# A change to a kernel

A Trainium2 kernel in Tile. Each change is traced through the code before it is run; then its result is given, and at the end why.

## The inputs

From the reference program:

~~~python
D_MODEL = 1024
BATCH = 1
SEQ = 256
DEPTH = 2
GRID_W = 64
CTX_LEN = 256
BRANCH_WIDTH = 512
N_BRANCH = 3
LRU_WIDTH = BRANCH_WIDTH
LRU_BLOCKS = 8
LRU_BLOCK = LRU_WIDTH // LRU_BLOCKS
LRU_C = 8.0
CONV_W = 4
CONV_LEFT = 2
HG_HEADS = 4
HG_DK = 128
HG_DV = BRANCH_WIDTH // HG_HEADS
HG_QK = HG_HEADS * HG_DK
HG_WIDTH = HG_HEADS * HG_DV
HG_CHUNK = 64
NA_HEADS = 8
NA_DH = BRANCH_WIDTH // NA_HEADS
NA_WIDTH = NA_HEADS * NA_DH
WIN_R = 8
WIN_C = 16
ROPE_BASE = 10000.0
MASK_VALUE = -1e30
D_FF = 4 * D_MODEL
EPS = 1e-6
PROJ_SIZES = (LRU_WIDTH, LRU_WIDTH, HG_QK, 2 * HG_QK, HG_WIDTH, HG_WIDTH, 3 * NA_WIDTH, N_BRANCH * D_MODEL)
D_IN = sum(PROJ_SIZES)
kernel_name = 'hybrid_rglru_hgrn2_natten_dit_block'
F32 = jnp.float32
_drawn_inputs = setup_inputs
def setup_inputs(seed: int = 0) -> dict:
    key = jax.random.key(seed)
    ks = jax.random.split(key, 26)
    def nrm(k, shape, s):
        return jax.random.normal(k, shape, F32) * s
    a0 = jax.random.uniform(ks[15], (DEPTH, 2, LRU_WIDTH), F32, 0.9, 0.999)
    root = a0 ** (1.0 / LRU_C)
    lru_lambda = jnp.log(root) - jnp.log1p(-root)
    return {
        'x': nrm(ks[0], (BATCH, SEQ, D_MODEL), 1.0),
        'c': nrm(ks[1], (BATCH, D_MODEL), 1.0),
        'ctx': nrm(ks[2], (BATCH, CTX_LEN, D_MODEL), 1.0),
        'c_ctx': nrm(ks[3], (D_MODEL,), 1.0),
        'ada_w': nrm(ks[4], (DEPTH, D_MODEL, 6 * D_MODEL), 0.5 * D_MODEL ** -0.5),
        'ada_b': nrm(ks[5], (DEPTH, 6 * D_MODEL), 0.02),
        'norm1_g': 1.0 + nrm(ks[6], (DEPTH, D_MODEL), 0.02),
        'norm2_g': 1.0 + nrm(ks[7], (DEPTH, D_MODEL), 0.02),
        'w_in': nrm(ks[8], (DEPTH, D_MODEL, D_IN), D_MODEL ** -0.5),
        'conv_w': nrm(ks[9], (DEPTH, CONV_W, LRU_WIDTH), CONV_W ** -0.5),
        'conv_b': nrm(ks[10], (DEPTH, LRU_WIDTH), 0.02),
        'lru_wa': nrm(ks[11], (DEPTH, 2, LRU_BLOCKS, LRU_BLOCK, LRU_BLOCK), LRU_BLOCK ** -0.5),
        'lru_ba': nrm(ks[12], (DEPTH, 2, LRU_WIDTH), 0.02),
        'lru_wx': nrm(ks[13], (DEPTH, 2, LRU_BLOCKS, LRU_BLOCK, LRU_BLOCK), LRU_BLOCK ** -0.5),
        'lru_bx': nrm(ks[14], (DEPTH, 2, LRU_WIDTH), 0.02),
        'lru_lambda': lru_lambda,
        'hg_lb_logits': nrm(ks[16], (2, DEPTH, HG_QK), 0.1),
        'hg_norm_g': 1.0 + nrm(ks[17], (DEPTH, HG_DV), 0.02),
        'na_q_norm_g': 1.0 + nrm(ks[18], (DEPTH, NA_DH), 0.02),
        'na_k_norm_g': 1.0 + nrm(ks[19], (DEPTH, NA_DH), 0.02),
        'na_rpb': nrm(ks[20], (DEPTH, NA_HEADS, 2 * WIN_R - 1, 2 * WIN_C - 1), 0.1),
        'w_branch': nrm(ks[21], (DEPTH, N_BRANCH, BRANCH_WIDTH, D_MODEL), BRANCH_WIDTH ** -0.5),
        'w_out': nrm(ks[22], (DEPTH, D_MODEL, D_MODEL), D_MODEL ** -0.5),
        'ffn_w1': nrm(ks[23], (DEPTH, D_MODEL, D_FF), D_MODEL ** -0.5),
        'ffn_w2': nrm(ks[24], (DEPTH, D_FF, D_MODEL), D_FF ** -0.5),
    }
def setup_inputs(seed=0):
    import zlib
    import numpy as np
    out = dict(_drawn_inputs(seed))
    spreads = {}
    factors = {'norm1_g': 4.786,
     'norm2_g': 4.712,
     'lru_ba': 30.378,
     'lru_bx': 22.491,
     'hg_lb_logits': 64.0,
     'hg_norm_g': 64.0,
     'na_q_norm_g': 24.288,
     'na_k_norm_g': 23.277,
     'na_rpb': 36.054,
     'conv_b': 2.839}
    for name, (base, spread) in spreads.items():
        noise = np.random.default_rng([zlib.crc32(name.encode()), seed]).standard_normal(out[name].shape)
        drawn = base * np.exp(spread * noise) if base else spread * noise
        out[name] = __import__('jax').numpy.asarray(drawn.astype(out[name].dtype))
    for name, factor in factors.items():
        out[name] = (out[name] * factor).astype(out[name].dtype)
    return out
~~~

## The kernel

This version passes the check below. Parts that the changes do not touch are left out, as marked.

~~~python
from collections import deque
from contextlib import ExitStack
import numpy as np
import concourse.bass as bass
import concourse.tile as tile
from concourse import mybir
from concourse._compat import with_exitstack
F32 = mybir.dt.float32
F32R = mybir.dt.float32r
U8 = mybir.dt.uint8
AF = mybir.ActivationFunctionType
ALU = mybir.AluOpType
AX = mybir.AxisListType
P = 128
D = 1024
KD = D // P
TL = 256
T2 = 512
DEPTH = 2
EPS = 1e-6
NPIECE = 148
NLEV = 7
BRANCH_ORDER = (1, 0, 2)
MIX_ORDER = ("ff", "fb", "hq", "tok0", "tok1", "aq", "ak", "og", "ax", "ag")
RATE = 1.0
PRM = {}
_o = 0
for _n, _w in (
    ("g1", 8), ("g2", 8), ("ada_b", 48), ("conv_w", 16), ("conv_b", 4), ("ba", 8), ("bx", 8),
    ("lam", 8), ("lbl", 16), ("hgg", 1), ("qg", 1), ("kg", 1),
):
    PRM[_n] = (_o, _w)
    _o += _w
NPRM = _o
def piece_index():
    idx, n = {}, 0
    def add(key):
        nonlocal n
        idx[key] = n
        n += 1
    for j in range(4):
# ... lines 42 to 52 left out
            add(("f1", q, i))
    for q in range(4):
        for d in range(8):
            add(("f2", q, d))
    assert n == NPIECE
    return idx
PIECE = piece_index()
class Piece:
    def __init__(self, keys, body, pre=None, post=None):
        self.keys, self.body, self.pre, self.post = keys, body, pre, post
class Lanes:
    def __init__(self):
        self.lanes, self.order, self.due = {}, deque(), 0.0
    def start(self, lane, steps):
        if lane not in self.lanes:
            self.lanes[lane] = deque()
            self.order.append(lane)
        self.lanes[lane].append(steps)
    def step(self, lane):
        q = self.lanes.get(lane)
        while q:
            try:
                next(q[0])
                return True
            except StopIteration:
                q.popleft()
        return False
    def tick(self, rate):
        self.due += rate
        while self.due >= 1.0:
            self.due -= 1.0
            for _ in range(len(self.order)):
                lane = self.order[0]
                self.order.rotate(-1)
                if self.step(lane):
                    break
    def flush(self, *lanes):
        for lane in lanes:
            while self.step(lane):
                pass
class State:
    pass
@with_exitstack
def hybrid_kernel(
    ctx: ExitStack, tc: tile.TileContext, xT, cT, wpack, ada0w, adaw, prm, lruw, biasd, consts, cs, gfr, masks, out
):
    nc = tc.nc
    ctx.enter_context(tc.manual_schedule(engines={mybir.EngineType.PE}))
    pool = lambda name, bufs=1, **kw: ctx.enter_context(tc.tile_pool(name=name, bufs=bufs, **kw))
    cpool = pool("const")
    wpool = pool("w")
    big = pool("big")
    ps = pool("ps", space=bass.MemoryType.PSUM)
    PSUM_BUFS = {"acc": 2, "H": 2, "A": 2, "AV": 1, "L": 1}
    def scr(name):
        return big.tile([P, T2], F32, tag="scr", name=name, bufs=6)
    def psum(tag, name):
        return ps.tile([P, T2], F32, tag=tag, name=name, bufs=PSUM_BUFS[tag])
    turn = [0]
    def acc4(name):
        turn[0] += 1
        return psum(("acc", "H")[turn[0] % 2], name)
    con = cpool.tile([P, 2, P], F32, name="con")
    sel = cpool.tile([P, 2], F32, name="sel")
    cst = cpool.tile([P, 2, 2, 64], F32, name="cst")
    gf = cpool.tile([P, 4, 64], F32, name="gf")
    ctab = cpool.tile([P, 2, 2, 2, 2, 64], F32, name="ctab")
    msk = cpool.tile([P, NLEV, P], U8, name="msk")
    cond = cpool.tile([P, KD, 2], F32, name="cond")
    cs32 = cpool.tile([P, KD, 32], F32, name="cs32")
    epst = cpool.tile([P, 2], F32, name="epst")
    bias = cpool.tile([P, 4, TL], F32, name="bias")
    pr = [cpool.tile([P, NPRM], F32, name=f"prm{l}") for l in range(DEPTH)]
    h = big.tile([P, KD, T2], F32, name="h")
    ident, ones = con[:, 0, :], con[:, 1, :]
    lbs, s8, hb, hg4, qg8 = [], [], [], [], []
    def par(l, nm):
        o, w = PRM[nm]
        return pr[l][:, o:o + w]
    def weights(l, key):
        cols = 2 * P if key[0] in ("tok0", "tok1", "proj") else P
        raw = wpool.tile([P, 1024], F32, tag="raw", name="raw", bufs=3)
        nc.sync.dma_start(out=raw, in_=wpack[l * NPIECE + PIECE[key]])
        lo = wpool.tile([P, 1024], F32R, tag="wlo", name="wlo", bufs=4)
        hi = wpool.tile([P, 1024], F32R, tag="whi", name="whi", bufs=4)
        split(hi, lo, raw)
        v = lambda t: t.rearrange("p (k c) -> p k c", c=cols)
        return v(hi), v(lo)
    def split(hi, lo, src, scale=None):
        if scale is None:
            nc.scalar.copy(hi, src)
            nc.vector.tensor_tensor(out=lo, in0=src, in1=hi.bitcast(F32), op=ALU.subtract)
        else:
            nc.scalar.mul(hi, src, scale)
            nc.vector.scalar_tensor_tensor(
                out=lo, in0=src, scalar=scale, in1=hi.bitcast(F32), op0=ALU.mult, op1=ALU.subtract
            )
    def mm3(dst, w, x, nk, c0, c1):
        (whi, wlo), (xhi, xlo) = w, x
        d = dst[:, c0:c1]
        run = 4 if c1 - c0 <= TL else 2
        for k in range(nk):
            nc.tensor.matmul(d, lhsT=whi[:, k, :], rhs=xhi[:, k, c0:c1], start=(k == 0), stop=False)
            nc.tensor.matmul(d, lhsT=whi[:, k, :], rhs=xlo[:, k, c0:c1], start=False, stop=False)
            nc.tensor.matmul(d, lhsT=wlo[:, k, :], rhs=xhi[:, k, c0:c1], start=False, stop=(k == nk - 1))
            if k % run == run - 1:
                yield
    def layer_scalars():
        lg = par(0, "lbl").rearrange("p (d l h) -> p d l h", d=2, l=DEPTH)
        mx = cpool.tile([P, 2, 4], F32, name="lbmx")
        nc.vector.tensor_max(mx, lg[:, :, 0, :], lg[:, :, 1, :])
        e = cpool.tile([P, 2, DEPTH, 4], F32, name="lbe")
        for l in range(DEPTH):
            nc.vector.tensor_sub(e[:, :, l, :], lg[:, :, l, :], mx)
        nc.scalar.activation(e, e, AF.Exp)
        sm = cpool.tile([P, 2, 4], F32, name="lbsm")
        nc.vector.tensor_add(sm, e[:, :, 0, :], e[:, :, 1, :])
        nc.vector.reciprocal(sm, sm)
        for l in range(DEPTH):
            nc.vector.tensor_mul(e[:, :, l, :], e[:, :, l, :], sm)
        cum = cpool.tile([P, 2, 4], F32, name="lbcum")
        for l in range(DEPTH):
            lb = cpool.tile([P, 2, 2, 4], F32, name=f"lb{l}")
# ... lines 176 to 181 left out
            nc.vector.tensor_scalar(out=lb[:, 0], in0=lb[:, 0], scalar1=0.5, scalar2=0.5, op0=ALU.mult, op1=ALU.add)
            lbs.append(lb)
        for l in range(DEPTH):
            lam = par(l, "lam")
            ab = cpool.tile([P, 8], F32, name=f"lab{l}")
            nc.vector.tensor_scalar_mul(ab, lam, -1.0)
            nc.vector.tensor_max(ab, ab, lam)
            y = cpool.tile([P, 8], F32, name=f"ly{l}")
            nc.scalar.activation(y, ab, AF.Exp, scale=-1.0)
            z = cpool.tile([P, 8], F32, name=f"lz{l}")
# ... lines 192 to 194 left out
            z2 = cpool.tile([P, 8], F32, name=f"lz2{l}")
            nc.vector.tensor_mul(z2, z, z)
            q = cpool.tile([P, 8], F32, name=f"lq{l}")
# ... lines 198 to 204 left out
            s = cpool.tile([P, 2, 8], F32, name=f"s8{l}")
            nc.vector.tensor_scalar_mul(s[:, 0], q, -4.0)
            nc.vector.tensor_scalar_mul(s[:, 1], q, 2.0)
            s8.append(s)
            b = cpool.tile([P, 2, 8], F32, name=f"hb{l}")
            nc.vector.tensor_scalar_mul(b[:, 0], par(l, "ba"), 0.5)
            nc.vector.tensor_scalar_mul(b[:, 1], par(l, "bx"), 0.5)
            hb.append(b)
            g4 = cpool.tile([P, 1], F32, name=f"hg4{l}")
            nc.vector.tensor_scalar_mul(g4, par(l, "hgg"), 0.25)
            hg4.append(g4)
            g8 = cpool.tile([P, 1], F32, name=f"qg8{l}")
            nc.vector.tensor_scalar_mul(g8, par(l, "qg"), 0.125)
            qg8.append(g8)
    def rope_tables(l):
        nc.gpsimd.dma_start(out=gf, in_=gfr[l])
        for i in range(4):
            if i % 2 == 0:
                nc.vector.tensor_scalar_mul(gf[:, i], gf[:, i], 0.125)
        for qk in range(2):
            for sc in range(2):
                g = gf[:, 2 * sc + qk, :]
                for hd in range(2):
                    for tt in range(2):
                        nc.vector.tensor_tensor(out=ctab[:, qk, sc, tt, hd, :], in0=cst[:, sc, tt, :], in1=g, op=ALU.mult)
    mod = [cpool.tile([P, 3, 2, 16], F32, name=f"mod{l}") for l in range(DEPTH)]
    def ada(l, third):
        pa = psum("AV", f"ada{l}{third}")
        for k in range(KD):
            for hf in range(2):
                raw = wpool.tile([P, 1024], F32, tag="raw", name="araw", bufs=3)
                nc.sync.dma_start(out=raw, in_=adaw[((l * 3 + third - 1) * KD + k) * 2 + hf])
                yield
                for g in range(2):
                    r0 = 32 * (2 * hf + g)
                    nc.tensor.matmul(
                        pa[r0:r0 + 32, :], lhsT=cs32[:, k, :], rhs=raw[:, g * 512:(g + 1) * 512],
                        start=(k == 0), stop=(k == KD - 1),
                    )
        sb = scr("adasb")
        nc.vector.tensor_copy(sb, pa)
        yield
        pt = psum("L", f"adat{l}{third}")
        for m in range(4):
            nc.tensor.transpose(pt[:, m * P:(m + 1) * P], sb[:, m * P:(m + 1) * P], ident)
        src = pt.rearrange("p (m g r) -> p m g r", m=4, g=4)
        bsl = par(l, "ada_b")[:, third * 16:(third + 1) * 16].rearrange("p (g m) -> p m g", m=4)
        for s in range(2):
            dst = mod[l][:, third, s, :].rearrange("p (g m) -> p m g", m=4)
            nc.vector.tensor_tensor(out=dst, in0=src[:, :, :, s], in1=bsl, op=ALU.add)
    def mods(l, section, s):
        return mod[l][:, section // 2, s, (section % 2) * 8:(section % 2) * 8 + 8]
    sacc = [None, None]
    def new_sums():
        t = scr("sums")
        sacc[0], sacc[1] = t[:, :TL], t[:, TL:]
    def square(d, s):
        sl = slice(s * TL, (s + 1) * TL)
        if d == 0:
            nc.scalar.activation(sacc[s], h[:, d, sl], AF.Square)
        else:
            sq = scr("sqt")
            nc.scalar.activation(sq[:, :TL], h[:, d, sl], AF.Square)
            nc.vector.tensor_add(sacc[s], sacc[s], sq[:, :TL])
    def rstd(s):
        p_ = psum("A", "nss")
        nc.tensor.matmul(p_[:, :TL], lhsT=ones, rhs=sacc[s], start=True, stop=True)
        r = scr("rstd")
        nc.scalar.activation(r[:, :TL], p_[:, :TL], AF.Sqrt, bias=epst[:, 0:1], scale=1.0 / D)
        nc.vector.reciprocal(r[:, :TL], r[:, :TL])
        return r
    def warm_sqrt():
        nc.scalar.activation(epst[:, 1:2], epst[:, 0:1], AF.Sqrt)
    def new_u():
        return big.tile([P, KD, T2], F32R, tag="xhi", name="xhi"), big.tile([P, KD, T2], F32R, tag="xlo", name="xlo")
    def norm_scale(l, s, nm, sc_section):
        return cpool.tile([P, 8], F32, name=f"A_{nm}{l}{s}")
    def modulated(u, r, a, b, k, s):
        hi, lo = u
        sl = slice(s * TL, (s + 1) * TL)
        t = scr("ut")[:, :TL]
        nc.vector.scalar_tensor_tensor(
            out=t, in0=h[:, k, sl], scalar=a[:, k:k + 1], in1=r[:, :TL], op0=ALU.mult, op1=ALU.mult
        )
        nc.scalar.activation(hi[:, k, sl], t, AF.Identity, bias=b[:, k:k + 1])
        nc.vector.scalar_tensor_tensor(
            out=lo[:, k, sl], in0=t, scalar=b[:, k:k + 1], in1=hi[:, k, sl].bitcast(F32), op0=ALU.add, op1=ALU.subtract
        )
    def normed(u, l, s, nm, sc_section, sh_section, delay):
        for _ in range(delay):
            yield
        r = rstd(s)
        a = norm_scale(l, s, nm, sc_section)
        nc.vector.scalar_tensor_tensor(
            out=a, in0=mods(l, sc_section, s), scalar=1.0, in1=par(l, nm), op0=ALU.add, op1=ALU.mult
        )
        for k in range(KD):
            modulated(u, r, a, mods(l, sh_section, s), k, s)
    def custom(t, off, dims):
        base = t if isinstance(t, bass.AP) else t[:]
        return bass.AP(tensor=base.tensor, offset=base.offset + off, ap=[list(base.ap[0])] + [list(x) for x in dims])
    def small_rstd(ss, n, rows, name, mp):
        v, r, t = (mp.tile([P, 16], F32, tag=f"{name}{i}", name=f"{name}{i}")[:, :rows] for i in range(3))
        nc.vector.tensor_scalar(out=v, in0=ss, scalar1=1.0 / n, scalar2=EPS, op0=ALU.mult, op1=ALU.add)
        nc.scalar.activation(r, v, AF.Sqrt)
        nc.vector.reciprocal(r, r)
        nc.vector.tensor_mul(t, r, r)
        nc.vector.tensor_mul(t, t, v)
        nc.vector.tensor_scalar(out=t, in0=t, scalar1=-0.5, scalar2=1.5, op0=ALU.mult, op1=ALU.add)
        nc.vector.tensor_mul(r, r, t)
        return r
    st = State()
    lanes = Lanes()
    def hgrn(l, j, TF, Q, vtok, sog, ys):
# ... lines 319 to 322 left out
        KK = hp.tile([P, 2, T2], F32, tag="KK", name="KK")
        QQ = hp.tile([P, 2, T2], F32, tag="QQ", name="QQ")
        At = hp.tile([P, 4, TL], F32, tag="At", name="At")
# ... lines 326 to 330 left out
        def bc(c):
            return bass.AP(tensor=c.tensor, offset=c.offset, ap=[list(c.ap[0]), [0, ns], [0, 2], [1, P]])
        def v4(p_):
            return p_[:, :Tq].rearrange("p (s a t) -> p s a t", a=2, t=P)
        def mixed(t, hh, c0, n):
            return custom(t, c0, [[2 * hh, n // (2 * hh)], [T2 + hh, 2], [1, hh]])
        def gather_k(lev):
            hh = 1 << lev
            km = scr("km")
            nc.vector.tensor_copy(custom(km, 0, [[2 * hh, Tq // (2 * hh)], [hh, 2], [1, hh]]), mixed(KK, hh, 0, Tq))
            return km
# ... lines 342 to 353 left out
        for lev in range(8):
# ... lines 355 to 378 left out
            if lev < 7:
# ... lines 380 to 382 left out
                else:
                    Tn = hp.tile([P, 2, nb], F32, tag=f"T{lev}", name=f"T{lev}")[:]
# ... lines 385 to 398 left out
        KT = scr("KT").rearrange("p (a b) -> p a b", b=P)
# ... lines 400 to 408 left out
        S0 = hp.tile([P, 2, P], F32, tag="S0", name="S0")
# ... lines 410 to 425 left out
        ss = hp.tile([P, 4], F32, tag="oss", name="oss")
# ... lines 427 to 440 left out
    def attention(l, j, qf, kf, vtok, ys):
# ... lines 442 to 444 left out
        for i, (f, T) in enumerate(((qf, Tq), (kf, T2))):
# ... lines 446 to 451 left out
            ss = mp.tile([P, 8], F32, tag=f"qss{i}", name="qss")
# ... lines 453 to 472 left out
        qT = mp.tile([P, T2], F32, tag="qT", name="qT")
# ... lines 474 to 478 left out
        kcT = mp.tile([P, TL], F32, tag="kcT", name="kcT")
        rot = mp.tile([P, 2, TL], F32, tag="rotT", name="rotT")
# ... lines 481 to 494 left out
        def score(hh, qt):
            hs = slice(64 * hh, 64 * hh + 64)
            sc = psum("A", "sc")
            s = mp.tile([P, T2], F32, tag="s", name="s", bufs=2)
            if qt < 2:
                qs = slice(qt * P, (qt + 1) * P)
                mx = mp.tile([P, 4], F32, tag="mx", name="mx", bufs=2)
# ... lines 502 to 516 left out
            else:
                mx = mp.tile([P, 2, 4], F32, tag="mxc", name="mxc", bufs=2)
# ... lines 519 to 537 left out
        PT = {}
        def turned(hh, qt, s):
# ... lines 540 to 542 left out
            if qt < 2:
                if qt == 0:
                    PT[hh] = mp.tile([P, 4, TL], F32, tag="PT", name="PT")
# ... lines 546 to 552 left out
        def applied(hh, qt):
            hs = slice(64 * hh, 64 * hh + 64)
            vs = slice(P + 64 * hh, P + 64 * hh + 64)
            if qt == 1:
                for c in range(4):
                    nc.tensor.matmul(po[hs, :TL], lhsT=vtok[:, c, vs], rhs=PT[hh][:, c, :], start=(c == 0), stop=(c == 3))
            elif qt == 2:
                for c in range(2):
                    nc.tensor.matmul(
                        po[hs, TL:], lhsT=vtok[:, 2 + c, vs], rhs=PT[hh, 2][:, c, :], start=(c == 0), stop=(c == 1)
                    )
# ... lines 564 to 574 left out
    def lru(l, j, xc, ge, gw, ys):
        Tq = T2 if l == 0 else TL
        mp = st.lp
        rr = mp.tile([P, 2, T2], F32, tag="lr", name="lr")
        tau = mp.tile([P, 2, T2], F32, tag="ltau", name="ltau")
        iis = [mp.tile([P, T2], F32, tag="li", name="li"), scr("li1")]
        for d in range(2):
# ... lines 582 to 590 left out
            nc.scalar.activation(rr[:, d], rr[:, d], AF.Exp, bias=s8[l][:, 0, c:c + 1], scale=s8[l][:, 0, c:c + 1])
            yield
        a = rr
        nc.scalar.activation(tau, tau, AF.Sqrt, scale=0.25)
# ... lines 595 to 616 left out
    def fin_forget(l, j, d, TF, p_):
        lb = lbs[l]
        nc.scalar.activation(TF[:, d], p_, AF.Tanh, scale=0.5)
        nc.vector.tensor_scalar(
            out=TF[:, d], in0=TF[:, d], scalar1=lb[:, 1, d, j:j + 1], scalar2=lb[:, 0, d, j:j + 1],
            op0=ALU.mult, op1=ALU.add,
        )
    def fin_query(Tq, Q, p_):
        nc.scalar.activation(Q[:, :Tq], p_[:, :Tq], AF.Tanh, scale=0.5)
        nc.vector.scalar_tensor_tensor(
            out=Q[:, :Tq], in0=Q[:, :Tq], scalar=1.0, in1=p_[:, :Tq], op0=ALU.add, op1=ALU.mult
        )
    def fin_outgate(l, Tq, sog, p_):
        nc.scalar.activation(sog[:, :Tq], p_[:, :Tq], AF.Tanh, scale=0.5)
        nc.vector.tensor_scalar(
            out=sog[:, :Tq], in0=sog[:, :Tq], scalar1=hg4[l], scalar2=hg4[l], op0=ALU.mult, op1=ALU.add
        )
    def fin_conv(l, j, xc, p_):
        cw = par(l, "conv_w")[:, 4 * j:4 * j + 4]
        nc.scalar.activation(xc, p_, AF.Identity, bias=par(l, "conv_b")[:, j:j + 1], scale=cw[:, 2:3])
        xv = xc.rearrange("p (s t) -> p s t", s=2)
        pv = p_.rearrange("p (s t) -> p s t", s=2)
        for tap, sh in ((0, -2), (1, -1), (3, 1)):
            a, b = max(0, -sh), TL - max(0, sh)
            nc.vector.scalar_tensor_tensor(
                out=xv[:, :, a:b], in0=pv[:, :, a + sh:b + sh], scalar=cw[:, tap:tap + 1], in1=xv[:, :, a:b],
                op0=ALU.mult, op1=ALU.add,
            )
    def fin_gelu(Tq, ge, p_):
        nc.scalar.activation(ge[:, :Tq], p_[:, :Tq], AF.Square)
        nc.vector.scalar_tensor_tensor(
            out=ge[:, :Tq], in0=ge[:, :Tq], scalar=1.0 / 0.044715, in1=p_[:, :Tq], op0=ALU.add, op1=ALU.mult
        )
        nc.scalar.activation(ge[:, :Tq], ge[:, :Tq], AF.Tanh, scale=0.044715 * float(np.sqrt(2.0 / np.pi)))
        nc.vector.scalar_tensor_tensor(
            out=ge[:, :Tq], in0=ge[:, :Tq], scalar=1.0, in1=p_[:, :Tq], op0=ALU.add, op1=ALU.mult
        )
    def open_mixers(l):
        T = T2 if l == 0 else TL
        st.es = ExitStack()
        yp = st.es.enter_context(tc.tile_pool(name=f"ys{l}", bufs=1))
        st.ys = yp.tile([P, 12, T], F32, tag="ys", name="ys")
        st.eh, st.ea = ExitStack(), ExitStack()
        st.hp = st.eh.enter_context(tc.tile_pool(name=f"mh{l}", bufs=1, reuse_waits="tile"))
    def open_mixers2(l):
        st.ap = st.ea.enter_context(tc.tile_pool(name=f"ma{l}", bufs=1, reuse_waits="tile", side="right"))
        st.lp = st.ea.enter_context(tc.tile_pool(name=f"ml{l}", bufs=1, reuse_waits="tile", side="right"))
    def mixer_pieces(l):
        T = T2 if l == 0 else TL
        out_pieces = []
        def simple(key, T, fin, pre=None, post=None):
            def body(ws):
                p_ = psum("acc", "p" + key[0])
                yield from mm3(p_, ws[0], st.u, KD, 0, T)
                fin(p_)
            out_pieces.append(Piece([(l, key)], body, pre, post))
        for j in range(4):
            m = State()
            def pre_f(j=j, m=m):
                if j == 0:
                    open_mixers(l)
                    rope_tables(l)
                lanes.flush("H")
                m.TF = st.hp.tile([P, 2, T2], F32, tag="TF", name="TF")
                m.Q = st.hp.tile([P, T2], F32, tag="Q", name="Q")
            fin0 = lambda p_, j=j, m=m: fin_forget(l, j, 0, m.TF, p_)
            fin1 = lambda p_, j=j, m=m: fin_forget(l, j, 1, m.TF, p_)
            finq = lambda p_, m=m: fin_query(T, m.Q, p_)
            if j > 0:
                simple(("ff", j), T2, fin0, pre_f)
                simple(("fb", j), T2, fin1)
                simple(("hq", j), T, finq)
            else:
                def group(ws, fins=(fin0, fin1, finq)):
                    pp = [acc4("pg") for _ in ws]
                    if l == 0:
                        for k in range(KD):
                            st.arrive(k)
                            for p_, (whi, wlo) in zip(pp, ws):
                                for a, b in ((whi, 0), (whi, 1), (wlo, 0)):
                                    nc.tensor.matmul(
                                        p_, lhsT=a[:, k, :], rhs=st.u[b][:, k, :], start=(k == 0 and a is whi and b == 0),
                                        stop=(k == KD - 1 and a is wlo),
                                    )
                    else:
                        for p_, w in zip(pp, ws):
                            yield from mm3(p_, w, st.u, KD, 0, TL)
                        fins[2](pp[2])
                        lanes.flush("N")
                        for p_, w in zip(pp[:2], ws):
                            yield from mm3(p_, w, st.u, KD, TL, T2)
                    for fin, p_ in zip(fins[:3 if l == 0 else 2], pp):
                        fin(p_)
                    yield
                out_pieces.append(Piece([(l, (nm, j)) for nm in ("ff", "fb", "hq")], group, pre_f))
            def tok(ws, m=m):
                m.vtok = st.ap.tile([P, 4, 2 * P], F32, tag="vtok", name="vtok", bufs=2)
                xhi, xlo = st.u
                for half in range(2):
                    p_ = psum("acc", "ptok")
                    for ti in range(2):
# ... lines 718 to 720 left out
                        for k in range(KD):
# ... lines 722 to 726 left out
                            if k % 4 == 3:
                                yield
                    nc.scalar.copy(m.vtok[:, 2 * half:2 * half + 2, :], p_.rearrange("p (a b) -> p a b", a=2))
            def post_tok(j=j, m=m):
                m.sog = st.hp.tile([P, T2], F32, tag="sog", name="sog")
                lanes.start("H", hgrn(l, j, m.TF, m.Q, m.vtok, m.sog, st.ys))
            pre_tok = (lambda: open_mixers2(l)) if j == 0 else None
            out_pieces.append(Piece([(l, ("tok0", j)), (l, ("tok1", j))], tok, pre_tok, post_tok))
            def pre_a(j=j, m=m):
                lanes.flush("A")
                nc.gpsimd.dma_start(out=bias, in_=biasd[l, j])
                m.qf = st.ap.tile([P, T2], F32, tag="qf", name="qf")
                m.kf = st.ap.tile([P, T2], F32, tag="kf", name="kf")
            simple(("aq", j), T, lambda p_, m=m: nc.scalar.copy(m.qf[:, :T], p_[:, :T]), pre_a)
            simple(
                ("ak", j), T2, lambda p_, m=m: nc.scalar.copy(m.kf, p_), None,
                lambda j=j, m=m: lanes.start("A", attention(l, j, m.qf, m.kf, m.vtok, st.ys)),
            )
            simple(("og", j), T, lambda p_, m=m: fin_outgate(l, T, m.sog, p_))
            def pre_l(j=j, m=m):
                lanes.flush("L")
                m.gw = st.lp.tile([P, 4, P], F32, tag="gw", name="gw")
                nc.gpsimd.dma_start(out=m.gw, in_=lruw[l, j])
                m.xc = st.lp.tile([P, T2], F32, tag="xc", name="xc")
                m.ge = st.lp.tile([P, T2], F32, tag="ge", name="ge")
            simple(("ax", j), T2, lambda p_, j=j, m=m: fin_conv(l, j, m.xc, p_), pre_l)
            simple(
                ("ag", j), T, lambda p_, m=m: fin_gelu(T, m.ge, p_), None,
                lambda j=j, m=m: lanes.start("L", lru(l, j, m.xc, m.ge, m.gw, st.ys)),
            )
        return out_pieces
    def merge_pieces(l):
        T = T2 if l == 0 else TL
        out_pieces = []
        m = State()
        def open_merge():
            lanes.flush("H")
            st.eh.close()
            m.pool = st.es.enter_context(tc.tile_pool(name=f"gates{l}", bufs=1, reuse_waits="tile"))
            m.sum = [st.ys[:, 4 * BRANCH_ORDER[0] + d] for d in range(4)]
        def open_sums():
            lanes.flush("A", "L")
            st.ea.close()
            mp = m.late = st.es.enter_context(tc.tile_pool(name=f"merge{l}", bufs=1, reuse_waits="tile", side="right"))
            mx = mp.tile([P, 4, T], F32, tag="m", name="m")
            m.sum += [mx[:, d] for d in range(4)]
            m.hi = mp.tile([P, KD, T], F32R, tag="mhi", name="mhi")
            m.lo = mp.tile([P, KD, T], F32R, tag="mlo", name="mlo")
        def start_ada():
            if l == 0:
                lanes.start("X", ada(0, 1))
                lanes.start("X", ada(0, 2))
        lane_of = {0: "L", 1: "H", 2: "A"}
        for bi, br in enumerate(BRANCH_ORDER):
            for dp in range(4):
                for i in range(2):
                    def gate(ws, i=i, dp=dp):
                        p_ = acc4("pg")
                        yield from mm3(p_, ws[0], st.u, KD, 0, T)
                        gt = m.pool.tile([P, T], F32, tag="gt", name="gt", bufs=3)
                        nc.scalar.activation(gt, p_[:, :T], AF.Tanh, scale=0.5)
                        m.gts = (m.gts if i else []) + [gt]
                    pre = open_merge if bi == dp == i == 0 else None
                    out_pieces.append(Piece([(l, ("gate", br, 2 * dp + i))], gate, pre))
                def pre_proj(bi=bi, br=br, dp=dp):
                    if dp == 0:
                        lanes.flush(lane_of[br])
                        m.yhi = m.pool.tile([P, 4, T], F32R, tag="yhi", name="yhi")
                        m.ylo = m.pool.tile([P, 4, T], F32R, tag="ylo", name="ylo")
                        for k in range(4):
                            split(m.yhi[:, k], m.ylo[:, k], st.ys[:, 4 * br + k])
                    if bi == 0 and dp == 2:
                        open_sums()
                        start_ada()
                def proj(ws, bi=bi, dp=dp):
                    gts = m.gts
                    whi, wlo = ws[0]
                    for i in range(2):
                        d = 2 * dp + i
                        p_ = acc4("pp")
                        cs_ = slice(i * P, (i + 1) * P)
                        yield from mm3(p_, (whi[:, :, cs_], wlo[:, :, cs_]), (m.yhi, m.ylo), 4, 0, T)
                        dst = m.sum[d] if bi == 0 else gts[i]
                        nc.vector.scalar_tensor_tensor(
# ... lines 811 to 814 left out
                        if bi == 2:
                            split(m.hi[:, d], m.lo[:, d], m.sum[d], 0.5)
                out_pieces.append(Piece([(l, ("proj", br, dp))], proj, pre_proj))
        def pre_out():
            warm_sqrt()
            lanes.flush("X")
            st.u2 = new_u()
            new_sums()
        def finished(d, s):
            square(d, s)
        def after(s):
            lanes.start("N", normed(st.u2, l, s, "g2", 4, 3, 2))
        out_pieces += down_pieces(l, "out", (), lambda: (m.hi, m.lo), 2, T, finished, after, pre_out)
        return out_pieces
    def residual(l, p_, d, section, s):
        sl = slice(s * TL, (s + 1) * TL)
        nc.vector.scalar_tensor_tensor(
            out=h[:, d, sl], in0=p_[:, sl], scalar=mods(l, section, s)[:, d:d + 1], in1=h[:, d, sl],
            op0=ALU.mult, op1=ALU.add,
        )
    def down_pieces(l, kind, sub, x, section, T, finished, after, pre=None):
        ns = T // TL
        out_pieces = []
        split_last = after is not None and ns > 1
        for d in range(4 if split_last else 8):
            def body(ws, d=d):
                p_ = acc4("pd")
                yield from mm3(p_, ws[0], x(), 8, 0, T)
                for s in range(ns):
                    residual(l, p_, d, section, s)
                    finished(d, s)
                if after is not None and d == 7:
                    after(0)
            out_pieces.append(Piece([(l, (kind,) + sub + (d,))], body, pre if d == 0 else None))
        if split_last:
            def group(ws):
                pp = [acc4("pd") for _ in ws]
                for s in range(ns):
                    for i, (p_, w) in enumerate(zip(pp, ws)):
                        yield from mm3(p_, w, x(), 8, s * TL, (s + 1) * TL)
                        residual(l, p_, 4 + i, section, s)
                        finished(4 + i, s)
                    after(s)
            out_pieces.append(Piece([(l, (kind,) + sub + (d,)) for d in range(4, 8)], group))
        return out_pieces
    def ffn_pieces(l):
        T = T2 if l == 0 else TL
        last = l == DEPTH - 1
        out_pieces = []
        m = State()
        m.hid = {}
        def open_ffn():
            st.es.close()
            m.es = ExitStack()
            m.pool = m.es.enter_context(tc.tile_pool(name=f"ffn{l}", bufs=1, reuse_waits="tile"))
            lanes.flush("N")
        def fin(q, i, p_):
            if i == 0:
                m.hid[q] = (
                    m.pool.tile([P, 8, T], F32R, tag="hhi", name="hhi", bufs=2),
                    m.pool.tile([P, 8, T], F32R, tag="hlo", name="hlo", bufs=2),
                )
            hhi, hlo = m.hid[q]
            rl = m.pool.tile([P, T], F32, tag="rl", name="rl", bufs=3)
            nc.scalar.activation(rl, p_[:, :T], AF.Relu)
            nc.vector.tensor_mul(rl, rl, rl)
            split(hhi[:, i], hlo[:, i], rl)
        def up(q):
            i0 = 0
            if q == 0 and T > TL:
                i0 = 4
                def group(ws):
                    pp = [acc4("pf") for _ in ws]
                    for p_, w in zip(pp, ws):
                        yield from mm3(p_, w, st.u2, KD, 0, TL)
                    lanes.flush("N")
                    for i, (p_, w) in enumerate(zip(pp, ws)):
                        yield from mm3(p_, w, st.u2, KD, TL, T2)
                        fin(0, i, p_)
                out_pieces.append(Piece([(l, ("f1", 0, i)) for i in range(4)], group, lambda: (first_half(), open_ffn2())))
            for i in range(i0, 8):
                def body(ws, i=i):
                    p_ = acc4("pf")
                    yield from mm3(p_, ws[0], st.u2, KD, 0, T)
                    fin(q, i, p_)
                out_pieces.append(Piece([(l, ("f1", q, i))], body, open_ffn if q == 0 and i == 0 else None))
        def first_half():
            q_ = lanes.lanes["N"]
            n = len(q_)
            while len(q_) == n and lanes.step("N"):
                pass
        def open_ffn2():
            st.es.close()
            m.es = ExitStack()
            m.pool = m.es.enter_context(tc.tile_pool(name=f"ffn{l}", bufs=1, reuse_waits="tile"))
            for i in range(3):
                lanes.start("X", ada(l + 1, i)) if l + 1 < DEPTH else None
        def done(d, s):
            if last:
                nc.sync.dma_start(out=out[:, d, :], in_=h[:, d, :TL])
            else:
                square(d, s)
        def after(s):
            if not last:
                lanes.start("N", normed(st.u, l + 1, s, "g1", 1, 0, 2))
        def pre_last():
            lanes.flush("X")
            if not last:
                st.u = new_u()
                new_sums()
        def down(q):
            if q < 3:
                return down_pieces(l, "f2", (q,), lambda: m.hid[q], 5, T, lambda d, s: None, None)
            return down_pieces(l, "f2", (q,), lambda: m.hid[q], 5, T, done, after, pre_last)
        up(0)
        for q in range(1, 4):
# ... lines 931 to 933 left out
        def close():
            m.es.close()
        return out_pieces, close
    def start():
        nc.sync.dma_start(out=cond, in_=cT)
        for l in range(DEPTH):
            nc.gpsimd.dma_start(out=pr[l], in_=prm[l])
        nc.gpsimd.dma_start(out=con, in_=consts[:, 0:2, :])
        nc.gpsimd.dma_start(out=sel, in_=consts[:, 2, 0:2])
        nc.gpsimd.dma_start(out=cst, in_=cs)
        nc.vector.memset(epst, EPS)
        nc.vector.memset(cs32, 0.0)
        sig = cpool.tile([P, KD, 2], F32, name="sigc")
        nc.scalar.activation(sig, cond, AF.Tanh, scale=0.5)
        nc.vector.tensor_scalar(out=sig, in0=sig, scalar1=0.5, scalar2=0.5, op0=ALU.mult, op1=ALU.add)
        nc.vector.tensor_tensor(out=cs32[:, :, 0:2], in0=cond, in1=sig, op=ALU.mult)
        st.ss = ExitStack()
        sp = st.ss.enter_context(tc.tile_pool(name="start", bufs=1, side="right"))
        for k in range(0, KD, 2):
            nc.scalar.dma_start(out=h[:, k:k + 2, :], in_=xT[:, k:k + 2, :])
        mskf = sp.tile([P, NLEV, P], F32, name="mskf")
# ... lines 955 to 962 left out
        a = cpool.tile([P, 2, 8], F32, name="A_start")
        pt = psum("L", "adat")
        raws, sbs = {}, {}
        def load(k):
            if k < KD:
                raws[k] = sp.tile([P, KD, 2 * P], F32, tag="a0", name="a0", bufs=3)
                nc.sync.dma_start(out=raws[k], in_=ada0w[k])
        def products(k):
            pa = psum("AV", "ada00")
            for i in range(KD):
                r0 = 32 * (i % 4)
                nc.tensor.matmul(
                    pa[r0:r0 + 32, :2 * P], lhsT=cs32[:, i, :], rhs=raws[k][:, i, :], start=(i < 4), stop=(i >= 4)
                )
            sbs[k] = sp.tile([P, 2 * P], F32, tag="sb0", name="sb0", bufs=2)
            nc.vector.tensor_copy(sbs[k], pa[:, :2 * P])
        def turned(k):
            dst = pt[:, 4 * k:4 * k + 4]
# ... lines 981 to 1012 left out
    closers = []
    for l in range(DEPTH):
        pieces += mixer_pieces(l) + merge_pieces(l)
        fp, close = ffn_pieces(l)
        nxt = len(pieces) + len(fp)
        pieces += fp
        closers.append((nxt, close))
    todo = [key for p in pieces for key in p.keys]
    ready = deque()
    pos = [0]
    def fetch(n):
        while len(ready) < n and pos[0] < len(todo):
            l, key = todo[pos[0]]
            ready.append(weights(l, key))
            pos[0] += 1
    closes = dict(closers)
    for n, piece in enumerate(pieces):
        if n in closes:
            closes[n]()
        if piece.pre is not None:
            piece.pre()
        fetch(len(piece.keys))
        ws = [ready.popleft() for _ in piece.keys]
        fetch(max(1, 4 - len(ws)))
        for _ in piece.body(ws):
            lanes.tick(RATE)
        if piece.post is not None:
            piece.post()
    lanes.flush(*list(lanes.lanes))
    closers[-1][1]()
def _lay(inputs):
    f = {k: np.ascontiguousarray(np.asarray(v)) for k, v in inputs.items()}
    x, ctx = f["x"][0], f["ctx"][0]
    toks = np.concatenate([x, ctx], axis=0)
    a = {}
    a["xT"] = toks.T.reshape(KD, P, T2).transpose(1, 0, 2)
    a["cT"] = np.stack([f["c"][0], f["c_ctx"]], -1).reshape(KD, P, 2).transpose(1, 0, 2)
    wp = np.empty((DEPTH, NPIECE, P, 1024), np.float32)
    fold = lambda w, nk: w.reshape(nk, P, -1).transpose(1, 0, 2).reshape(P, 1024)
    col0 = {"ax": 0, "ag": 512, "hq": 1024, "ff": 1536, "fb": 2048, "og": 3072, "aq": 3584, "ak": 4096}
    for l in range(DEPTH):
        w = f["w_in"][l]
        for key, i in PIECE.items():
            nm = key[0]
            if nm in col0:
                c = col0[nm] + key[1] * P
                wp[l, i] = fold(w[:, c:c + P], 8)
            elif nm in ("tok0", "tok1"):
                r = slice(0, 512) if nm == "tok0" else slice(512, 1024)
                j = key[1]
                cols = np.concatenate([w[r, 2560 + j * P:2560 + (j + 1) * P], w[r, 4608 + j * P:4608 + (j + 1) * P]], 1)
                wp[l, i] = fold(cols, 4)
            elif nm == "gate":
                c = 5120 + key[1] * D + key[2] * P
                wp[l, i] = fold(w[:, c:c + P], 8)
            elif nm == "proj":
                wp[l, i] = fold(f["w_branch"][l, key[1]][:, key[2] * 256:(key[2] + 1) * 256], 4)
            elif nm == "out":
                wp[l, i] = fold(f["w_out"][l][:, key[1] * P:(key[1] + 1) * P], 8)
            elif nm == "f1":
                c = key[1] * D + key[2] * P
                wp[l, i] = fold(f["ffn_w1"][l][:, c:c + P], 8)
            else:
                wp[l, i] = fold(f["ffn_w2"][l][key[1] * D:(key[1] + 1) * D, key[2] * P:(key[2] + 1) * P], 8)
    a["wpack"] = wp.reshape(DEPTH * NPIECE, P, 1024)
    a["ada0w"] = f["ada_w"][0][:, :2048].reshape(KD, P, 2, KD, P).transpose(3, 1, 0, 2, 4).reshape(KD, P, KD, 2 * P)
    aw = f["ada_w"].reshape(DEPTH, KD, P, 3, 2, 1024).transpose(0, 3, 1, 4, 2, 5)
    a["adaw"] = aw.reshape(DEPTH * 3, KD * 2, P, 1024)[1:].reshape(-1, P, 1024)
    pm = np.empty((DEPTH, P, NPRM), np.float32)
    tl = lambda v: v.reshape(-1, P).T
    for l in range(DEPTH):
        for nm, v in (
            ("g1", tl(f["norm1_g"][l])), ("g2", tl(f["norm2_g"][l])), ("ada_b", tl(f["ada_b"][l])),
            ("conv_w", f["conv_w"][l].reshape(4, 4, P).transpose(2, 1, 0).reshape(P, 16)),
            ("conv_b", tl(f["conv_b"][l])),
            ("ba", f["lru_ba"][l].reshape(2, 4, P).transpose(2, 1, 0).reshape(P, 8)),
            ("bx", f["lru_bx"][l].reshape(2, 4, P).transpose(2, 1, 0).reshape(P, 8)),
            ("lam", f["lru_lambda"][l].reshape(2, 4, P).transpose(2, 1, 0).reshape(P, 8)),
            ("lbl", f["hg_lb_logits"].reshape(2, DEPTH, 4, P).transpose(3, 0, 1, 2).reshape(P, 16)),
            ("hgg", f["hg_norm_g"][l].reshape(P, 1)),
            ("qg", np.tile(f["na_q_norm_g"][l], 2).reshape(P, 1)),
            ("kg", np.tile(f["na_k_norm_g"][l], 2).reshape(P, 1)),
# ... lines 1095 to 1097 left out
    a["prm"] = pm
    lw = np.zeros((DEPTH, 4, P, 2, 2, P), np.float32)
    for gi, nm in enumerate(("lru_wa", "lru_wx")):
        w = f[nm].reshape(DEPTH, 2, 4, 2, 64, 64)
        for b in range(2):
            lw[:, :, b * 64:(b + 1) * 64, :, gi, b * 64:(b + 1) * 64] = w[:, :, :, b].transpose(0, 2, 3, 1, 4)
    a["lruw"] = lw.reshape(DEPTH, 4, P, 4, P)
    r = np.arange(4)
    col = np.arange(64)
    d_row = r[None, :] - r[:, None] + 7
    d_col = np.clip(col[None, :] - col[:, None], -15, 15) + 15
    start = np.clip(col - 8, 0, 48)
    ok = (col[None, :] >= start[:, None]) & (col[None, :] < start[:, None] + 16)
    b = f["na_rpb"][:, :, d_row[:, None, :, None], d_col[None, :, None, :]]
    b = np.where(ok[None, None, None, :, None, :], b, np.float32(-1e30)).reshape(DEPTH, 4, 2, 2, P, TL)
    a["biasd"] = b.transpose(0, 1, 4, 2, 3, 5).reshape(DEPTH, 4, P, 4, TL)
    i = np.arange(P)
    con = np.zeros((P, 3, P), np.float32)
# ... lines 1116 to 1122 left out
    dd = np.arange(64)
    pos = np.where(dd[None, :] < 32, t[:, None] // 64, t[:, None] % 64).astype(np.float32)
    ang = pos * inv[dd % 16][None, :]
    sgn = np.where(dd % 32 < 16, np.float32(-1.0), np.float32(1.0))
    tab = np.stack([np.cos(ang), np.sin(ang) * sgn]).astype(np.float32)
    a["cs"] = tab.reshape(2, 2, P, 64).transpose(2, 0, 1, 3)
    swap = dd ^ 16
    gr = np.stack([f["na_q_norm_g"], f["na_k_norm_g"], f["na_q_norm_g"][:, swap], f["na_k_norm_g"][:, swap]], 1)
    a["gfr"] = np.broadcast_to(gr[:, None], (DEPTH, P, 4, 64))
    mk = np.zeros((P, NLEV, P), np.float32)
    for lev in range(NLEV):
        mk[:, lev] = (i[:, None] >> (lev + 1) == i[None, :] >> (lev + 1)) & (i[:, None] >> lev != i[None, :] >> lev)
    a["masks"] = mk
    return {k: np.ascontiguousarray(v) for k, v in a.items()}
_ORDER = ["xT", "cT", "wpack", "ada0w", "adaw", "prm", "lruw", "biasd", "consts", "cs", "gfr", "masks"]
def build(nc, arrays):
    args = [
        nc.dram_tensor(f"in_{n}", arrays[n].shape, mybir.dt.from_np(arrays[n].dtype), kind="ExternalInput").ap()
        for n in _ORDER
    ]
    args.append(nc.dram_tensor("out_0", (P, KD, TL), F32, kind="ExternalOutput").ap())
    with tile.TileContext(nc) as tc:
        hybrid_kernel(tc, *args)
def kernel(**inputs):
    import concourse.bacc as bacc
    from concourse.bass_utils import run_bass_kernel_spmd
    arrays = _lay(inputs)
    nc = bacc.Bacc("TRN2", target_bir_lowering=False, num_devices=1)
    build(nc, arrays)
    r = run_bass_kernel_spmd(nc, [{f"in_{n}": arrays[n] for n in _ORDER}], core_ids=[0])
    o = r.results[0]["out_0"]
    return np.ascontiguousarray(o.transpose(2, 1, 0).reshape(1, TL, D))
~~~

## The check

Each version is built for the chip and then run in the instruction-level simulator with its race detector on. The run must end, and the outputs must be finite and agree with the reference within bounds. A version can fail by a data race, a semaphore race, a deadlock, NaN or inf, wrong values, a read of memory that it has not written, or a refusal by the build. The simulator fills memory that was never written with NaN and refuses most reads of bytes that still belong to an earlier tile. Tile gives a tile its slot at its first write; tiles of one tag take their slots in the order in which the code first writes them, while other ready work may be reordered; a deadlock over slots is found when the kernel is built.

## Change 1, to the kernel above

~~~diff
--- before.py
+++ after.py
@@ -22,7 +22,7 @@
 NLEV = 7
 BRANCH_ORDER = (1, 0, 2)
 MIX_ORDER = ("ff", "fb", "hq", "tok0", "tok1", "aq", "ak", "og", "ax", "ag")
-RATE = 1.0
+SPACING = {"H": 2, "A": 3, "L": 2, "N": 1, "X": 1}
 PRM = {}
 _o = 0
 for _n, _w in (
@@ -62,30 +62,25 @@
         self.keys, self.body, self.pre, self.post = keys, body, pre, post
 class Lanes:
     def __init__(self):
-        self.lanes, self.order, self.due = {}, deque(), 0.0
+        self.lanes, self.next, self.now = {}, {}, 0
     def start(self, lane, steps):
-        if lane not in self.lanes:
-            self.lanes[lane] = deque()
-            self.order.append(lane)
-        self.lanes[lane].append(steps)
+        self.lanes.setdefault(lane, deque()).append(steps)
+        self.next.setdefault(lane, 0)
     def step(self, lane):
         q = self.lanes.get(lane)
         while q:
             try:
                 next(q[0])
+                self.next[lane] = self.now + SPACING[lane]
                 return True
             except StopIteration:
                 q.popleft()
         return False
-    def tick(self, rate):
-        self.due += rate
-        while self.due >= 1.0:
-            self.due -= 1.0
-            for _ in range(len(self.order)):
-                lane = self.order[0]
-                self.order.rotate(-1)
-                if self.step(lane):
-                    break
+    def tick(self):
+        self.now += 1
+        for lane in sorted(self.lanes, key=lambda x: self.next[x]):
+            if self.next[lane] <= self.now and self.step(lane):
+                break
     def flush(self, *lanes):
         for lane in lanes:
             while self.step(lane):
@@ -228,19 +223,21 @@
                     for tt in range(2):
                         nc.vector.tensor_tensor(out=ctab[:, qk, sc, tt, hd, :], in0=cst[:, sc, tt, :], in1=g, op=ALU.mult)
     mod = [cpool.tile([P, 3, 2, 16], F32, name=f"mod{l}") for l in range(DEPTH)]
-    def ada(l, third):
+    def ada(l, third, ahead):
         pa = psum("AV", f"ada{l}{third}")
-        for k in range(KD):
-            for hf in range(2):
-                raw = wpool.tile([P, 1024], F32, tag="raw", name="araw", bufs=3)
-                nc.sync.dma_start(out=raw, in_=adaw[((l * 3 + third - 1) * KD + k) * 2 + hf])
-                yield
-                for g in range(2):
-                    r0 = 32 * (2 * hf + g)
-                    nc.tensor.matmul(
-                        pa[r0:r0 + 32, :], lhsT=cs32[:, k, :], rhs=raw[:, g * 512:(g + 1) * 512],
-                        start=(k == 0), stop=(k == KD - 1),
-                    )
+        raws = deque()
+        for n in range(4 * KD + ahead):
+            if n < 4 * KD:
+                raw = scr("araw")
+                nc.sync.dma_start(out=raw, in_=adaw[(l * 3 + third - 1) * 4 * KD + n])
+                raws.append(raw)
+            if n >= ahead:
+                i = n - ahead
+                k, r0 = i // 4, 32 * (i % 4)
+                nc.tensor.matmul(
+                    pa[r0:r0 + 32, :], lhsT=cs32[:, k, :], rhs=raws.popleft(), start=(k == 0), stop=(k == KD - 1)
+                )
+            yield
         sb = scr("adasb")
         nc.vector.tensor_copy(sb, pa)
         yield
@@ -659,6 +656,7 @@
         st.eh, st.ea = ExitStack(), ExitStack()
         st.hp = st.eh.enter_context(tc.tile_pool(name=f"mh{l}", bufs=1, reuse_waits="tile"))
     def open_mixers2(l):
+        rope_tables(l)
         st.ap = st.ea.enter_context(tc.tile_pool(name=f"ma{l}", bufs=1, reuse_waits="tile", side="right"))
         st.lp = st.ea.enter_context(tc.tile_pool(name=f"ml{l}", bufs=1, reuse_waits="tile", side="right"))
     def mixer_pieces(l):
@@ -675,7 +673,6 @@
             def pre_f(j=j, m=m):
                 if j == 0:
                     open_mixers(l)
-                    rope_tables(l)
                 lanes.flush("H")
                 m.TF = st.hp.tile([P, 2, T2], F32, tag="TF", name="TF")
                 m.Q = st.hp.tile([P, T2], F32, tag="Q", name="Q")
@@ -774,8 +771,8 @@
             m.lo = mp.tile([P, KD, T], F32R, tag="mlo", name="mlo")
         def start_ada():
             if l == 0:
-                lanes.start("X", ada(0, 1))
-                lanes.start("X", ada(0, 2))
+                lanes.start("X", ada(0, 1, 2))
+                lanes.start("X", ada(0, 2, 2))
         lane_of = {0: "L", 1: "H", 2: "A"}
         for bi, br in enumerate(BRANCH_ORDER):
             for dp in range(4):
@@ -908,7 +905,7 @@
             m.es = ExitStack()
             m.pool = m.es.enter_context(tc.tile_pool(name=f"ffn{l}", bufs=1, reuse_waits="tile"))
             for i in range(3):
-                lanes.start("X", ada(l + 1, i)) if l + 1 < DEPTH else None
+                lanes.start("X", ada(l + 1, i, 3)) if l + 1 < DEPTH else None
         def done(d, s):
             if last:
                 nc.sync.dma_start(out=out[:, d, :], in_=h[:, d, :TL])
@@ -1035,7 +1032,7 @@
         ws = [ready.popleft() for _ in piece.keys]
         fetch(max(1, 4 - len(ws)))
         for _ in piece.body(ws):
-            lanes.tick(RATE)
+            lanes.tick()
         if piece.post is not None:
             piece.post()
     lanes.flush(*list(lanes.lanes))
@@ -1076,8 +1073,8 @@
                 wp[l, i] = fold(f["ffn_w2"][l][key[1] * D:(key[1] + 1) * D, key[2] * P:(key[2] + 1) * P], 8)
     a["wpack"] = wp.reshape(DEPTH * NPIECE, P, 1024)
     a["ada0w"] = f["ada_w"][0][:, :2048].reshape(KD, P, 2, KD, P).transpose(3, 1, 0, 2, 4).reshape(KD, P, KD, 2 * P)
-    aw = f["ada_w"].reshape(DEPTH, KD, P, 3, 2, 1024).transpose(0, 3, 1, 4, 2, 5)
-    a["adaw"] = aw.reshape(DEPTH * 3, KD * 2, P, 1024)[1:].reshape(-1, P, 1024)
+    aw = f["ada_w"].reshape(DEPTH, KD, P, 3, 4, 512).transpose(0, 3, 1, 4, 2, 5)
+    a["adaw"] = aw.reshape(DEPTH * 3, KD * 4, P, 512)[1:].reshape(-1, P, 512)
     pm = np.empty((DEPTH, P, NPRM), np.float32)
     tl = lambda v: v.reshape(-1, P).T
     for l in range(DEPTH):
~~~

### Trace

1. Hunks in order.
   - `RATE` becomes `SPACING`, with keys H, A, L, N, X.
   - `Lanes` drops `order`/`due` for `next`/`now`. `tick()` takes no argument.
   - `ada(l, third, ahead)`: the weight tile moves from tag `raw` (3 bufs, [P,1024]) to tag `scr` (6 bufs, [P,512]). Loads run `ahead` trips before their matmul. It touches PSUM tag `AV`.
   - `rope_tables(l)` moves from `pre_f` to `open_mixers2`. It touches `gf` and `ctab`.
   - Calls: ahead 2 in `start_ada`, ahead 3 in `open_ffn2`; `lanes.tick()` in the main loop.
   - `adaw` is laid out as 512-column pieces.

2. Does the new scheduler run as Python? `self.next` is an attribute, while `next(q[0])` inside `step` is still the builtin. `start` does `setdefault(lane, 0)`, so every lane in `self.lanes` has a `next`. `tick` iterates over `sorted(...)`, a list, so a step that starts a lane cannot break the loop. Printed starts use H, A, L, N, X, all in `SPACING`. `first_half` uses only `lanes.lanes["N"]` and `lanes.step("N")`. The changed call site is the only printed use of `RATE`. An exhausted lane returns False and the loop tries the next lane. No stall is possible, because `flush` ignores `next`.

3. Are the `adaw` indices right? `ada_w` is (2, 1024, 6144). Reshaped to (2, 8, 128, 3, 4, 512) and transposed (0,3,1,4,2,5) it is (layer, third, k, part, P, 512). As (6, 32, 128, 512)[1:] it gives 160 pieces. The index is `(l * 3 + third - 1) * 4 * KD + n`. For (0,1) it starts at 0, for (1,0) at 64, and for (1,2) it ends at 128 + 31 = 159. Piece n = 4k + part holds columns part·512, and the matmul takes `k, r0 = i // 4, 32 * (i % 4)`. The old code put `2*hf+g` at the same row and columns. The values match.

4. The trips of `ada`, ahead = 3: n = 0, 1, 2 only load. n = 3 loads piece 3 and multiplies piece 0. n = 16 loads 16 and multiplies 13. n = 31 loads the last and multiplies 28. n = 32, 33, 34 multiply 29, 30, 31. All 32 are loaded and popped once, and the deque ends empty. Start is set on i = 0..3 and stop on i = 28..31.
   Do the four `start` flags in one bank clear each other? Each writes 32 partitions at 0, 32, 64 or 96, and the Trainium skill's PSUM page confines `first_mm` clearing to the written quadrants of the bank. The groups are independent. Operands are F32 [128,32] and [128,512], output [32,512], one bank. `rhs` starts at partition 0 for all, so all use one row tile.

5. Who holds slots of `scr` while an `ada` is suspended? After a yield it holds `ahead` tiles, and at the next load `ahead + 1`, since the load precedes the pop. That is 3 and 4 at most for the two settings. A deadlock needs more than 6 live in code order, because first writes follow code order and the PE is manually scheduled in code order.

6. Layer 0 merge: `open_sums()` does `lanes.flush("A", "L")`, and `open_merge` has already flushed H, so no mixer lane holds a `scr` tile when `start_ada` runs. The printed gate, proj and `split` code takes no `scr` tile; four lines of `proj` are left out. The two generators sit in one lane, so they run one after the other. Peak is 3, then `adasb` with an empty deque. `pre_out` flushes X before `new_sums()`. This closes.

7. Layer 0 FFN: `open_ffn2` starts three adas after `first_half`. Here `sums` may still be live, because `rstd(1)` has to read its second half. At the first trips: `sums` 1 + raws up to 4 = 5. When the N step comes, by a tick or by `lanes.flush("N")`, X holds 3. The matmul in `rstd` is the last reader of `sums`, and `r` is first written after it. Then there are 3 raws + `r` + one `ut` = 5, and each `ut` is dead in code order before the next. Even counting `sums` through this, 6 is reached and not passed. `normed` has no yield after `rstd`, so no `r` is held while X proceeds. `pre_last` flushes X before the new `new_sums()` and the `sqt` tiles. No cycle is formed.

8. Does the PSUM side collide? `pa` takes `AV` (1 buf) for the length of an ada, and `pt` takes `L`. In both windows attention and lru are flushed, so no mixer lane stands on these tags. `rstd` uses `A`. The second `pa` is first written after the `adasb` copy of the first. This closes by lane order.

9. Are modulation values still written before being read? `mods(0, 2..5)` come from thirds 1 and 2, flushed in `pre_out` before the first `residual`. `mods(1, ...)` come from thirds 0 to 2, flushed in `pre_last` before `after` starts the `normed` of layer 1. The flushes, not the pace, order these.

10. Does `ctab` still precede its use? `open_mixers2(0)` runs as the pre of the first tok piece. The attention lane starts after `ak`, two pieces later. For layer 1 the rewrite comes after layer 0's attention was flushed in `open_sums`, so layer 0's tables are not overwritten early. `gf` and `ctab` are whole tiles in `const`, and Tile tracks their dependencies. The group between does not read them in printed lines; attention's own reads are left out.

11. Can a lane now run ahead of its producer? `hgrn` gets `m.sog` at `post_tok`, but `fin_outgate` writes it only in the later `og` piece, so a fast H lane would read unwritten memory. Layer 0 has 4 + 4 + 4 ticks before that write; layer 1 has 2 + 4 + 2. With spacing 2, H gets at most about 6 and 4 steps. Before, H ran on every tick while alone and alternated once A joined, at least as many. H is slower here, so the read is no earlier, though its line is left out. `attention` and `lru` start after all their printed inputs are written.

12. Do slower lanes break tile reuse? `pre_f` flushes H before `TF` and `Q`, `pre_a` flushes A before `bias`, `qf`, `kf`, and `pre_l` flushes L before `gw`, `xc`, `ge`. `vtok` has two buffers: when tok j writes, A of j-2 was flushed in `pre_a` of j-1 and H of j-1 in `pre_f` of j. These hold at any pace. What hgrn, attention and lru hold in `scr` across yields is left out, and their overlap shifts: L of j-1 may now stand half done beside H and A for longer. The old rotation also suspended these lanes together, but that count cannot be formed from the printed lines.

13. Space: no new tag, and `scr` and `raw` keep their sizes. The ada loads take their `scr` slots in a code order that step 5 to 7 shows to be executable.

14. Weighing: indices, trip counts, flags and flushes close. The riskiest new access is the `araw` DMA into `scr` during the layer 0 FFN, closed by the count of at most 6 and by `lanes.flush("X")` in `pre_last`. The residue is mixer-lane `scr` pressure under the new pacing, which would show as a deadlock. The forecast is a pass.

Verdict before the run: it passes the check (chance of passing: 82 in 100).

### Result

The version passed the check.

## Why change 1 passed

A near version was refused by the build:

~~~text
ValueError: Not enough space for pool "merge0" with 44 kb per partition, max_allocated=0 in MemoryType.SB. There was 41.84375 kb per partition left
  Pool allocated at kernel.py:767
  line 1148, in kernel: build(nc, arrays)
  line 1142, in build: hybrid_kernel(tc, *args)
~~~

From that version to this one:

~~~diff
--- before.py
+++ after.py
@@ -224,14 +224,14 @@
                         nc.vector.tensor_tensor(out=ctab[:, qk, sc, tt, hd, :], in0=cst[:, sc, tt, :], in1=g, op=ALU.mult)
     mod = [cpool.tile([P, 3, 2, 16], F32, name=f"mod{l}") for l in range(DEPTH)]
-    def ada(l, third, pl, bufs):
+    def ada(l, third, ahead):
         pa = psum("AV", f"ada{l}{third}")
         raws = deque()
-        for n in range(4 * KD + bufs - 1):
+        for n in range(4 * KD + ahead):
             if n < 4 * KD:
-                raw = pl.tile([P, 512], F32, tag="araw", name="araw", bufs=bufs)
+                raw = scr("araw")
                 nc.sync.dma_start(out=raw, in_=adaw[(l * 3 + third - 1) * 4 * KD + n])
                 raws.append(raw)
-            if n >= bufs - 1:
-                i = n - bufs + 1
+            if n >= ahead:
+                i = n - ahead
                 k, r0 = i // 4, 32 * (i % 4)
                 nc.tensor.matmul(
@@ -657,4 +657,5 @@
         st.hp = st.eh.enter_context(tc.tile_pool(name=f"mh{l}", bufs=1, reuse_waits="tile"))
     def open_mixers2(l):
+        rope_tables(l)
         st.ap = st.ea.enter_context(tc.tile_pool(name=f"ma{l}", bufs=1, reuse_waits="tile", side="right"))
         st.lp = st.ea.enter_context(tc.tile_pool(name=f"ml{l}", bufs=1, reuse_waits="tile", side="right"))
@@ -673,5 +674,4 @@
                 if j == 0:
                     open_mixers(l)
-                    rope_tables(l)
                 lanes.flush("H")
                 m.TF = st.hp.tile([P, 2, T2], F32, tag="TF", name="TF")
@@ -772,6 +772,6 @@
         def start_ada():
             if l == 0:
-                lanes.start("X", ada(0, 1, m.late, 2))
-                lanes.start("X", ada(0, 2, m.late, 2))
+                lanes.start("X", ada(0, 1, 2))
+                lanes.start("X", ada(0, 2, 2))
         lane_of = {0: "L", 1: "H", 2: "A"}
         for bi, br in enumerate(BRANCH_ORDER):
@@ -906,5 +906,5 @@
             m.pool = m.es.enter_context(tc.tile_pool(name=f"ffn{l}", bufs=1, reuse_waits="tile"))
             for i in range(3):
-                lanes.start("X", ada(l + 1, i, m.pool, 4)) if l + 1 < DEPTH else None
+                lanes.start("X", ada(l + 1, i, 3)) if l + 1 < DEPTH else None
         def done(d, s):
             if last:
~~~

A tight place is space at `open_sums()`. The rule comes from the message: pool `merge0` must fit in the 41.84375 kb per partition still free when it opens.

In layer 0, T is 512. `mx` takes 4·512·4 bytes = 8 KiB, and `mhi` and `mlo` take 8·512·4 = 16 KiB each, 40 KiB in all. That fits with 1.84375 to spare.

The near version called `ada(0, 1, m.late, 2)` and took `pl.tile([P, 512], F32, tag="araw", name="araw", bufs=bufs)`. Two buffers of 2 KiB add 4, which gives the message's 44 kb, 2.15625 too much.

The line that keeps it right is `raw = scr("araw")`. The `scr` tag already exists in `big` as `[P, T2]` F32 with 6 buffers, the same 2 KiB a tile, so the loads borrow slots and `merge0` stays at 40.

Borrowing raises slot pressure. In this window `open_merge` and `open_sums` have flushed H, A and L. `ada(0, 1, 2)` holds at most 3 tiles, and `lanes.flush("X")` precedes `new_sums()`, so the count stays within 6 as far as the printed lines show.

On a chip. No chip run of this version is shown, and a pass in the simulator leaves that open.

The trace in hindsight. Step 7 counts a window that does not arise. In the last `out` group 8 ticks follow `after(0)`, so the first `normed` ends there, and `first_half()` then runs the second to its end before `open_ffn2` starts an ada. No `ada` tile is live when `rstd(1)` reads `sums`, so the step's 5 and 6 are overcounts, its "X holds 3" is false, and the peak there is 4; its conclusion stands. Step 13 decided the space question: "no new tag, and `scr` and `raw` keep their sizes". It formed no sum for `merge0`, where 40 of 41.84375 kb is used. Steps 5 to 7 close the slot pressure that replaces it: recounted, 3 and 4 tiles for ahead 2 and 3, never above 6. Step 3's 160 pieces and last index 159 also hold.

Step 11's comparison with the old pace leaves out the L lane of the previous j and rests on unprinted lines of `hgrn` and `lru`. Step 12 rests on unprinted lines too. The pass settles both doubts, an early read of `sog` and a `scr` deadlock from mixer pacing, for the simulator's run.

To carry over. When a streaming buffer moves to another pool, add its bufs times bytes to that pool where it opens and compare with what is left; if it borrows an existing tag whose tiles are no smaller instead, count the live tiles against that tag's bufs.
